# Semaphore hand-off for the first tile's high and low halves of m, between ScalarE, GpSimd, VectorE and TensorE, at the start of the residual and FFN-in phase

A Trainium2 kernel in raw Bass, reviewed for correctness before it was run.

## The reference

~~~python
import math
import jax
import jax.numpy as jnp
from jax import lax
import numpy as np
D_MODEL = 1024
BATCH = 1
SEQ = 1024
DEPTH = 1
GRID_W = 64
CTX_LEN = 256
EPS = 1e-6
ROPE_THETA = 10000.0
Q_BLOCK = 128
BRANCH_WIDTH = D_MODEL // 2
N_BRANCH = 3
DA_HEADS = 4
DA_V_DIM = BRANCH_WIDTH // DA_HEADS
DA_QK_DIM = DA_V_DIM // 2
POOL_WINDOWS = (2, 4, 8, 16)
POOL_GROUPS = 4
POOL_GROUP = BRANCH_WIDTH // POOL_GROUPS
WA_HEAD_DIM = 64
WA_HEADS = BRANCH_WIDTH // WA_HEAD_DIM
WA_KV_HEADS = 2
WA_GROUP = WA_HEADS // WA_KV_HEADS
WA_WINDOW = 128
WA_BLOCK = 128
D_FF = ((8 * D_MODEL + 3 * 256 - 1) // (3 * 256)) * 256
IN_SPLITS = (
    DA_HEADS * 2 * DA_QK_DIM,
    DA_HEADS * 2 * DA_QK_DIM,
    DA_HEADS * DA_V_DIM,
    BRANCH_WIDTH,
    WA_HEADS * WA_HEAD_DIM,
    WA_KV_HEADS * WA_HEAD_DIM,
    WA_KV_HEADS * WA_HEAD_DIM,
    N_BRANCH * D_MODEL,
)
IN_WIDTH = (3 * DA_HEADS * 2 * DA_QK_DIM - DA_HEADS * 2 * DA_QK_DIM + DA_HEADS * DA_V_DIM
            + BRANCH_WIDTH + WA_HEADS * WA_HEAD_DIM + 2 * WA_KV_HEADS * WA_HEAD_DIM
            + N_BRANCH * D_MODEL)
kernel_name = 'hybrid_diffattn_pool_swa_adaln_block'
def rms_norm(x, g):
    xf = x.astype(jnp.float32)
    y = xf * lax.rsqrt(jnp.mean(xf * xf, axis=-1, keepdims=True) + EPS)
    return (y * g.astype(jnp.float32)).astype(x.dtype)
def modulate(x, g, shift, scale):
    return rms_norm(x, g) * (1 + scale) + shift
def axial_rope_tables(n, dim):
    rows = n // GRID_W
    row = jnp.repeat(jnp.arange(rows, dtype=jnp.float32), GRID_W)
    col = jnp.tile(jnp.arange(GRID_W, dtype=jnp.float32), rows)
    n_freq = dim // 4
    inv = ROPE_THETA ** (-jnp.arange(n_freq, dtype=jnp.float32) / n_freq)
    ang = jnp.concatenate([row[:, None] * inv, col[:, None] * inv], axis=-1)
    return jnp.cos(ang), jnp.sin(ang)
def apply_rope(x, cos, sin):
    shp = (cos.shape[0],) + (1,) * (x.ndim - 3) + (cos.shape[1],)
    cs = cos.reshape(shp).astype(x.dtype)
    sn = sin.reshape(shp).astype(x.dtype)
    x1 = x[..., 0::2]
    x2 = x[..., 1::2]
    return jnp.stack([x1 * cs - x2 * sn, x1 * sn + x2 * cs], axis=-1).reshape(x.shape)
def split_mixer_inputs(z):
    b, n = z.shape[:2]
    parts = []
    start = 0
    for w in IN_SPLITS:
        parts.append(z[..., start:start + w])
        start += w
    qa, ka, va, u, qw, kw, vw, gates = parts
    return (qa.reshape(b, n, DA_HEADS, 2, DA_QK_DIM),
            ka.reshape(b, n, DA_HEADS, 2, DA_QK_DIM),
            va.reshape(b, n, DA_HEADS, DA_V_DIM),
            u,
            qw.reshape(b, n, WA_HEADS, WA_HEAD_DIM),
            kw.reshape(b, n, WA_KV_HEADS, WA_HEAD_DIM),
            vw.reshape(b, n, WA_KV_HEADS, WA_HEAD_DIM),
            gates)
def diff_attention(q, k, v, lam, g_sub, lam_init):
    b, nq = q.shape[:2]
    nb = nq // Q_BLOCK
    qb = q.reshape((b, nb, Q_BLOCK) + q.shape[2:]).swapaxes(0, 1)
    scale = DA_QK_DIM ** -0.5
    def one(qblk):
        s = jnp.einsum('bqhsd,bkhsd->bhsqk', qblk, k).astype(jnp.float32) * scale
        p = jax.nn.softmax(s, axis=-1)
        a = p[:, :, 0] - lam * p[:, :, 1]
        return jnp.einsum('bhqk,bkhe->bqhe', a.astype(v.dtype), v)
    o = lax.map(one, qb).swapaxes(0, 1).reshape(b, nq, DA_HEADS, DA_V_DIM)
    o = rms_norm(o, g_sub) * (1 - lam_init)
    return o.reshape(b, nq, DA_HEADS * DA_V_DIM)
def multiscale_pool(u, w_pool, pool_scale):
    b, n, _ = u.shape
    uf = u.reshape(b, n, POOL_GROUPS, POOL_GROUP).astype(jnp.float32)
    csum = jnp.concatenate([jnp.zeros((b, 1, POOL_GROUPS, POOL_GROUP), jnp.float32),
                            lax.cumsum(uf, axis=1)], axis=1)
    w = jnp.array(POOL_WINDOWS, dtype=jnp.int32)
    t = jnp.arange(n, dtype=jnp.int32)[:, None]
    lo = jnp.clip(t - w // 2, 0, n)
    hi = jnp.clip(t + w - w // 2, 0, n)
    grp = jnp.arange(POOL_GROUPS)[None, :]
    wsum = csum[:, hi, grp] - csum[:, lo, grp]
    count = (hi - lo).astype(jnp.float32)[..., None]
    pooled = (wsum / count - uf).astype(u.dtype)
    y = jnp.einsum('bngc,gcd->bngd', pooled, w_pool).reshape(b, n, BRANCH_WIDTH)
    return y * pool_scale
def sink_softmax(s, sink):
    sk = sink.astype(jnp.float32)[:, :, None, None]
    m = jnp.maximum(jnp.max(s, axis=-1, keepdims=True), sk)
    e = jnp.exp(s - m)
    return e / (jnp.sum(e, axis=-1, keepdims=True) + jnp.exp(sk - m))
def window_sink_attention(q, k, v, kc, vc, sink):
    b, n = q.shape[:2]
    nb = n // WA_BLOCK
    pad = ((0, 0), (WA_BLOCK, WA_BLOCK), (0, 0), (0, 0))
    kp = jnp.pad(k, pad)
    vp = jnp.pad(v, pad)
    qb = q.reshape(b, nb, WA_BLOCK, WA_KV_HEADS, WA_GROUP, WA_HEAD_DIM).swapaxes(0, 1)
    sink_g = sink.reshape(WA_KV_HEADS, WA_GROUP)
    scale = WA_HEAD_DIM ** -0.5
    band = 3 * WA_BLOCK
    rel = jnp.arange(band)[None, :] - WA_BLOCK - jnp.arange(WA_BLOCK)[:, None]
    band_ok = jnp.abs(rel) <= WA_WINDOW
    def one(args):
        i, qblk = args
        kb = lax.dynamic_slice_in_dim(kp, i * WA_BLOCK, band, axis=1)
        vb = lax.dynamic_slice_in_dim(vp, i * WA_BLOCK, band, axis=1)
        kpos = (i - 1) * WA_BLOCK + jnp.arange(band)
        ok = band_ok & ((kpos >= 0) & (kpos < n))[None, :]
        s_band = jnp.einsum('bqkgd,bjkd->bkgqj', qblk, kb).astype(jnp.float32) * scale
        s_band = jnp.where(ok, s_band, -jnp.inf)
        s_ctx = jnp.einsum('bqkgd,bjkd->bkgqj', qblk, kc).astype(jnp.float32) * scale
        p = sink_softmax(jnp.concatenate([s_band, s_ctx], axis=-1), sink_g)
        vv = jnp.concatenate([vb, vc], axis=1)
        return jnp.einsum('bkgqj,bjkd->bqkgd', p.astype(v.dtype), vv)
    o = lax.map(one, (jnp.arange(nb, dtype=jnp.int32), qb))
    return o.swapaxes(0, 1).reshape(b, n, WA_HEADS * WA_HEAD_DIM)
def context_sink_attention(q, k, v, sink):
    b, n = q.shape[:2]
    qg = q.reshape(b, n, WA_KV_HEADS, WA_GROUP, WA_HEAD_DIM)
    s = jnp.einsum('bqkgd,bjkd->bkgqj', qg, k).astype(jnp.float32) * WA_HEAD_DIM ** -0.5
    p = sink_softmax(s, sink.reshape(WA_KV_HEADS, WA_GROUP))
    o = jnp.einsum('bkgqj,bjkd->bqkgd', p.astype(v.dtype), v)
    return o.reshape(b, n, WA_HEADS * WA_HEAD_DIM)
def merge_branches(ya, yb, yc, gates, w_branch, w_out):
    b, n = gates.shape[:2]
    g = jax.nn.sigmoid(gates.reshape(b, n, N_BRANCH, D_MODEL))
    m = (g[:, :, 0] * (ya @ w_branch[0]) + g[:, :, 1] * (yb @ w_branch[1])
         + g[:, :, 2] * (yc @ w_branch[2]))
    return m @ w_out
def swiglu(h, w_in, w_out):
    gate, up = jnp.split(h @ w_in, 2, axis=-1)
    return (jax.nn.silu(gate) * up) @ w_out
def setup_inputs(seed: int = 0) -> dict:
    key = jax.random.key(seed)
    ks = jax.random.split(key, 17)
    def nrm(k, shape, s):
        return jax.random.normal(k, shape, jnp.float32) * s
    return {
        'x': nrm(ks[0], (BATCH, SEQ, D_MODEL), 1.0),
        'c': nrm(ks[1], (BATCH, D_MODEL), 1.0),
        'ctx': nrm(ks[2], (BATCH, CTX_LEN, D_MODEL), 1.0),
        'c_ctx': nrm(ks[3], (D_MODEL,), 1.0),
        'w_ada': nrm(ks[4], (DEPTH, D_MODEL, 6 * D_MODEL), 0.5 * D_MODEL ** -0.5),
        'b_ada': nrm(ks[5], (DEPTH, 6 * D_MODEL), 0.02),
        'norm_g': 1.0 + nrm(ks[6], (DEPTH, 4, D_MODEL), 0.02),
        'w_in': nrm(ks[7], (DEPTH, D_MODEL, IN_WIDTH), D_MODEL ** -0.5),
        'da_lambda': nrm(ks[8], (DEPTH, 4, DA_QK_DIM), 0.1),
        'da_subln_g': 1.0 + nrm(ks[9], (DEPTH, DA_V_DIM), 0.02),
        'pool_w': nrm(ks[10], (DEPTH, POOL_GROUPS, POOL_GROUP, POOL_GROUP), POOL_GROUP ** -0.5),
        'pool_scale': 1.0 + nrm(ks[11], (DEPTH, BRANCH_WIDTH), 0.02),
        'wa_sink': nrm(ks[12], (DEPTH, WA_HEADS), 0.5),
        'w_branch': nrm(ks[13], (DEPTH, N_BRANCH, BRANCH_WIDTH, D_MODEL), BRANCH_WIDTH ** -0.5),
        'w_out': nrm(ks[14], (DEPTH, D_MODEL, D_MODEL), D_MODEL ** -0.5),
        'w_ffn_in': nrm(ks[15], (DEPTH, D_MODEL, 2 * D_FF), D_MODEL ** -0.5),
        'w_ffn_out': nrm(ks[16], (DEPTH, D_FF, D_MODEL), D_FF ** -0.5),
    }
def reference(x, c, ctx, c_ctx, w_ada, b_ada, norm_g, w_in, da_lambda, da_subln_g,
              pool_w, pool_scale, wa_sink, w_branch, w_out, w_ffn_in, w_ffn_out):
    n = x.shape[1]
    cos_a, sin_a = axial_rope_tables(n, DA_QK_DIM)
    cos_w, sin_w = axial_rope_tables(n, WA_HEAD_DIM)
    xc = ctx
    for l in range(DEPTH):
        mod_x = jnp.split((jax.nn.silu(c) @ w_ada[l] + b_ada[l])[:, None, :], 6, axis=-1)
        mod_c = jnp.split((jax.nn.silu(c_ctx) @ w_ada[l] + b_ada[l])[None, None, :], 6, axis=-1)
        lam_init = 0.8 - 0.6 * math.exp(-0.3 * l)
        lp = da_lambda[l].astype(jnp.float32)
        lam = jnp.exp(jnp.sum(lp[0] * lp[1])) - jnp.exp(jnp.sum(lp[2] * lp[3])) + lam_init
        hc = modulate(xc, norm_g[l, 0], mod_c[0], mod_c[1])
        qac, kac, vac, uc, qwc, kwc, vwc, gatec = split_mixer_inputs(hc @ w_in[l])
        h = modulate(x, norm_g[l, 0], mod_x[0], mod_x[1])
        qa, ka, va, u, qw, kw, vw, gate = split_mixer_inputs(h @ w_in[l])
        qa = apply_rope(qa, cos_a, sin_a)
        ka = apply_rope(ka, cos_a, sin_a)
        qw = apply_rope(qw, cos_w, sin_w)
        kw = apply_rope(kw, cos_w, sin_w)
        ya = diff_attention(qa, jnp.concatenate([ka, kac], axis=1),
                            jnp.concatenate([va, vac], axis=1), lam, da_subln_g[l], lam_init)
        yb = multiscale_pool(u, pool_w[l], pool_scale[l])
        yc = window_sink_attention(qw, kw, vw, kwc, vwc, wa_sink[l])
        mix = merge_branches(ya, yb, yc, gate, w_branch[l], w_out[l])
        x = x + mod_x[2] * rms_norm(mix, norm_g[l, 1])
        h2 = modulate(x, norm_g[l, 2], mod_x[3], mod_x[4])
        x = x + mod_x[5] * rms_norm(swiglu(h2, w_ffn_in[l], w_ffn_out[l]), norm_g[l, 3])
        if l < DEPTH - 1:
            yac = diff_attention(qac, kac, vac, lam, da_subln_g[l], lam_init)
            ybc = multiscale_pool(uc, pool_w[l], pool_scale[l])
            ycc = context_sink_attention(qwc, kwc, vwc, wa_sink[l])
            mixc = merge_branches(yac, ybc, ycc, gatec, w_branch[l], w_out[l])
            xc = xc + mod_c[2] * rms_norm(mixc, norm_g[l, 1])
            h2c = modulate(xc, norm_g[l, 2], mod_c[3], mod_c[4])
            xc = xc + mod_c[5] * rms_norm(swiglu(h2c, w_ffn_in[l], w_ffn_out[l]), norm_g[l, 3])
    return x
_drawn_inputs = setup_inputs
def setup_inputs(seed=0):
    import zlib
    import numpy as np
    out = dict(_drawn_inputs(seed))
    spreads = {}
    factors = {'norm_g': 4.145, 'da_lambda': 5.024, 'da_subln_g': 8.0, 'pool_scale': 8.0, 'wa_sink': 8.0}
    for name, (base, spread) in spreads.items():
        noise = np.random.default_rng([zlib.crc32(name.encode()), seed]).standard_normal(out[name].shape)
        drawn = base * np.exp(spread * noise) if base else spread * noise
        out[name] = jnp.asarray(drawn.astype(out[name].dtype))
    for name, factor in factors.items():
        out[name] = (out[name] * factor).astype(out[name].dtype)
    return out
~~~

## The kernel before

This version failed with a semaphore race:

~~~text
SemaphoreRace: Activation (I-13739) increments semaphore 203:rs_m_hi from 1 to 2 and is not ordered after DVE (I-14322)'s wait for it >= 1, which can be met by DVE (I-14320) (incremented it to 1) and also by this update: on hardware the wait may pass after either.
~~~

Parts that the change does not touch are left out, as marked.

~~~python
import math
from contextlib import ExitStack
import numpy as np
import concourse.bass as bass
from concourse import mybir
F32 = mybir.dt.float32
F32R = mybir.dt.float32r
BF16 = mybir.dt.bfloat16
ALU = mybir.AluOpType
ACT = mybir.ActivationFunctionType
AX = mybir.AxisListType
P = 128
D = 1024
SEQ = 1024
CTX = 256
TOK = SEQ + CTX
KC = D // P
TL = SEQ // P
TT = TOK // P
HALF = 512
NH = SEQ // HALF
GRID_W = 64
EPS = 1e-6
ROPE_THETA = 10000.0
HD = 64
DA_HEADS = 4
DA_V = 128
WA_HEADS = 8
WA_KV = 2
WA_GROUP = WA_HEADS // WA_KV
BW = 512
BC = BW // P
POOL_WINDOWS = (2, 4, 8, 16)
D_FF = ((8 * D + 3 * 256 - 1) // (3 * 256)) * 256
FC = D_FF // P
LAM_INIT = 0.8 - 0.6 * math.exp(-0.3 * 0)
SCALE = HD ** -0.5
MASKED = -1e30
GW = 3 * P
UNITS = 6
KH = KC // 2
# ... lines 42 to 65 left out
def overlay(nc, skip, name, shape, dtype=F32, side="left"):
    with ExitStack() as held:
        if skip:
            held.enter_context(nc.sbuf_tensor(f"{name}_skip", [P, skip], F32, side=side))
        return held.enter_context(nc.sbuf_tensor(name, shape, dtype, side=side))
def mixer_in(nc, sem, block, banks, io, keep):
    h_hi, h_lo, ident, neg_lam, sub_g = (keep[n] for n in ("h_hi", "h_lo", "ident", "neg_lam", "sub_g"))
    room = keep["room"][:]
    ADA, ADA_BUFS = 2 * KC, 8
    VW = 5 * HD
    PRODUCTS = 7
    UN = [(c, k) for c in range(3) for k in range(KC)]
    CH = [range(0, 4), range(4, 8), range(8, 10)]
    PAIRS = "ggrgrururgrgr" + "g" * 7
    NP = len(PAIRS)
# ... lines 81 to 83 left out
    with ExitStack() as ctx:
        sb = lambda n, s, d=F32: ctx.enter_context(nc.sbuf_tensor(n, s, d))
# ... lines 86 to 121 left out
        MOVING = [B11, T1, T3, B21, T2, B22, T4]
# ... lines 123 to 126 left out
        SWAP = [d ^ 1 for d in range(32)]
        LATE = [14, 15, 16, 17]
# ... lines 129 to 169 left out
        SPREAD = {2: {0: 8, 2: 9, 4: 10, 6: 11}, 3: {0: 12, 2: 13, 4: 14, 6: 15},
# ... lines 171 to 295 left out
        def _(pe):
# ... lines 297 to 309 left out
            BETWEEN = {12: 1, 13: 2, 14: 3, 15: 4}
# ... lines 311 to 368 left out
            BANK = (0, 2, 3, 0, 1, 2, 3)
            ONTO = (3, 5, 6)
# ... lines 371 to 392 left out
        SUMS = {1: 2, 2: 1, 4: 3, 5: 4}
# ... lines 394 to 901 left out
HEAD_DMAS = 7
# ... lines 903 to 923 left out
def diff(nc, sem, block, banks, io, keep):
    psum, ident, neg_lam, o, ss = keep["psum"], keep["ident"], keep["neg_lam"], keep["o"], keep["o_ss"]
    TILES = DA_HEADS * TL
    LAG_TURN, LAG_AV = 2, 3
    COLS = [(0, HALF), (HALF, HALF), (2 * HALF, TOK - 2 * HALF)]
    with ExitStack() as ctx:
        sb = lambda n, s, d=F32: ctx.enter_context(nc.sbuf_tensor(n, s, d))
# ... lines 931 to 943 left out
        PAD = max(POOL_WINDOWS) // 2
        WW = SEQ + 2 * PAD
        G, PIECES, RING_P = len(POOL_WINDOWS), 2 * KC, 3
# ... lines 947 to 962 left out
        RING = ("last", "low", "high")
        KEYS = {"low": range(0, 4), "high": range(4, 8), "last": range(8, TT)}
        STEPS = TILES + LAG_AV
# ... lines 966 to 1012 left out
        def _(pool):
# ... lines 1014 to 1017 left out
            for g, w in enumerate(POOL_WINDOWS):
# ... lines 1019 to 1026 left out
                ch.link(pool.tensor_tensor(other[:, 0:SEQ], other[:, 0:SEQ], upad[:, PAD:PAD + SEQ], ALU.subtract))
                pool.sem_inc(u_used, 1)
                ch.link(pool.tensor_copy(pooled_hi[:, g, :], other[:, 0:SEQ]))
                ch.link(pool.tensor_tensor(pooled_lo[:, g, :], other[:, 0:SEQ], pooled_hi[:, g, :].bitcast(F32), ALU.subtract))
# ... lines 1031 to 1043 left out
        def _(pe):
# ... lines 1045 to 1075 left out
            for i in range(STEPS):
# ... lines 1077 to 1079 left out
                if t >= 0:
# ... lines 1081 to 1085 left out
                    if t >= 1:
# ... lines 1087 to 1091 left out
                        pe.wait_ge(av_done, t)
                        pe.sem_inc(turned[b], 1)
                    else:
                        mm.then_inc(turned[b], 1)
# ... lines 1096 to 1100 left out
        def _(act):
            def exp(i, s):
                N = i
# ... lines 1104 to 1114 left out
            def copy_last(i):
# ... lines 1116 to 1128 left out
                else:
                    act.wait_ge(o_ready, t)
                    act.sem_inc(free[b], 1)
            def square(t):
                act.wait_ge(o_ready, t + 1)
                act.wait_ge(sq_done, t + 1)
                act.activation(junk[:], o[:, t:t + 1, :].rearrange("p a n -> p (a n)"), ACT.Square,
                               accum_out=ss[:, t:t + 1]).then_inc(sq_done, 1)
            act.sem_inc(sq_done, 1)
            for s in range(2):
                act.sem_inc(exp_done[s], 1)
            for i in range(STEPS):
                if i < TILES:
# ... lines 1142 to 1156 left out
        def _(v):
# ... lines 1158 to 1175 left out
            for b in range(2):
                v.sem_inc(free[b], 1)
            v.sem_inc(a_ready, 2)
            ch = Chain(v, dve)
            for i in range(STEPS):
# ... lines 1181 to 1194 left out
def window(nc, sem, block, banks, io, keep):
    psum, ident, y_hi, y_lo = keep["psum"], keep["ident"], keep["y_hi"], keep["y_lo"]
    o_da, ss, sub_g = keep["o"], keep["o_ss"], keep["sub_g"]
    KU = 2 * TL
    UN = WA_KV * KU
    BAND = 3 * P
    KEYS = CTX + BAND
    GROUPS = 2 * BC
    DA_STEPS = [9 + 3 * g for g in range(GROUPS)]
    POOL_STEPS = [7 + 3 * g for g in range(GROUPS)]
    ROW_STEPS = (4, 4, 5, 5)
    with ExitStack() as ctx:
        sb = lambda n, s, d=F32: ctx.enter_context(nc.sbuf_tensor(n, s, d))
# ... lines 1208 to 1248 left out
        STEPS = UN + 3
        COND_STEPS = (0, 1)
# ... lines 1251 to 1281 left out
        def _(sp):
# ... lines 1283 to 1286 left out
            sp.wait_ge(*att["cleared"])
            sp.sem_inc(passed, 1)
            load_v(0, v_in)
            for done in ("products", "last_out", "squares"):
# ... lines 1291 to 1315 left out
        def _(pe):
# ... lines 1317 to 1401 left out
            pe.wait_ge(*att["cleared"])
            pe.sem_inc(passed, 1)
            for i in range(STEPS):
                if i < UN:
# ... lines 1406 to 1435 left out
        def _(act):
# ... lines 1437 to 1460 left out
            def row_copy(n):
# ... lines 1462 to 1467 left out
                act.wait_ge(sums_read, n + 1)
                act.sem_inc(free[b], 1)
            def da_hi(g):
                b, used = slot("da", g)
# ... lines 1472 to 1478 left out
            act.wait_ge(*att["cleared"])
            act.sem_inc(passed, 1)
            for done in att["exps"]:
                act.wait_ge(*done[0])
            for s in range(2):
                act.sem_inc(exp_done[s], 1)
            act.wait_ge(*att["last_out"])
            for b in range(4):
                act.sem_inc(free[b], 1)
            for i in range(STEPS):
                if i < UN:
# ... lines 1490 to 1512 left out
        def _(pool):
# ... lines 1514 to 1517 left out
            for i, out in enumerate((gate_row[:], late_row)):
                pool.wait_ge(sums_read, 2 * i + 2)
                ch.link(pool.tensor_tensor(out, out, row_in_sb[2 * i], ALU.add))
                ch.link(pool.tensor_tensor(out, out, row_in_sb[2 * i + 1], ALU.mult))
            pool.sem_inc(late_ready, 1)
            pool.wait_ge(pw_in, 16)
            pool.tensor_copy(pw_hi[:], pw[:]).then_inc(pw_ready, 1)
# ... lines 1525 to 1535 left out
        def _(v):
# ... lines 1537 to 1555 left out
            def output(u):
# ... lines 1557 to 1562 left out
                v.wait_ge(o_ready, u + 1)
                v.sem_inc(free[b], 1)
            def copy_out(u, part):
                b, used = slot("turn", u, part)
# ... lines 1567 to 1590 left out
            v.wait_ge(*att["cleared"])
            v.sem_inc(passed, 1)
            v.memset(one[:], 1.0).then_inc(one_ready, 1)
            for i in range(STEPS):
# ... lines 1595 to 1658 left out
def merge(nc, sem, block, banks, io, keep):
    y_hi, y_lo, m = keep["y_hi"], keep["y_lo"], keep["m"]
    psum, first, done = keep["psum"], keep["merge_first"], keep["branches"]
    with ExitStack() as ctx:
        sb = lambda n, s, d=F32: ctx.enter_context(nc.sbuf_tensor(n, s, d))
# ... lines 1664 to 1745 left out
def residual_ffn_in(nc, sem, block, banks, io, keep):
    psum, ident, m, h2, b1_hi, b1_lo = (keep[n] for n in ("psum", "ident", "m", "h2", "b1_hi", "b1_lo"))
    A2, B2, row = keep["A2"], keep["B2"], keep["gate_row"]
    FH = TL // 2
    PRODUCTS = 7
    LAST = TL - 1
    stage = keep["stage"]
    with ExitStack() as ctx:
        sb = lambda n, s, d=F32: ctx.enter_context(nc.sbuf_tensor(n, s, d))
        w_in = keep["o_in"] + [sem(f"rs_w_in{j}") for j in range(2, 6)]
        before, passed, m_first = keep["merge"], sem("rs_passed"), sem("rs_m_first")
        FIRST = (0, 1, 5, 6, 2, 3, 4, 7)
        PLACE = {0: 0, 1: 1, 5: 2, 6: 3, 2: 4, 3: 5, 4: 0, 7: 1}
        chunk_at = lambda k: FIRST.index(k) + 1
        with ExitStack() as first:
            fb = lambda n, s, d=F32: first.enter_context(nc.sbuf_tensor(n, s, d))
# ... lines 1762 to 1764 left out
            ss, rs = fb("o_ss", [P, 2, 2]), fb("o_rs", [P, 2, 2])
        m_hi, m_lo = keep["cut_hi"], keep["cut_lo"]
        w_raw = [w[:] for w in stage] + [keep["o_raw"][:, j, :] for j in range(4)]
        x_in, x_out = ([sem(f"rs_{n}{j}") for j in range(2)] for n in ("x_in", "x_out"))
        w_hi_ready, w_lo_ready, m_hi_ready, m_lo_ready = (sem(f"rs_{n}") for n in ("w_hi", "w_lo", "m_hi", "m_lo"))
        acc_done, ss_ready, mean_ready, root_ready, taken = (sem(f"rs_{n}") for n in ("acc", "ss", "mean", "root", "taken"))
        x_ready, xn_ready, turned, full_ready, h_ready, sums_done, dve = (
# ... lines 1772 to 1780 left out
        i_in = keep["i_in"]
        f_hi = [m_hi[0][:, 0:KH], own_hi[:, 0], own_hi[:, 1], m_hi[0][:, KH:KC], m_hi[1][:, 0:KH], m_hi[1][:, KH:KC], own_hi[:, 2]]
        f_lo = [m_lo[0][:, 0:KH], own_lo[:, 0], own_lo[:, 1], m_lo[0][:, KH:KC], m_lo[1][:, 0:KH], m_lo[1][:, KH:KC], own_lo[:, 2]]
        parts = keep["m_parts"]
# ... lines 1785 to 1787 left out
        MOVING = [b11_part, t1_part, t3_part, b21_part, t2_part, b22_part, t4_part]
# ... lines 1789 to 1826 left out
        def _(sp):
            sp.wait_ge(*before["cleared"])
            sp.sem_inc(passed, 1)
            sp.wait_ge(*before["branch0"])
            for k in FIRST[2:]:
# ... lines 1832 to 1882 left out
        def _(pe):
            BANK = (0, 2, 3, 0, 1, 2, 3)
            ONTO = (3, 5, 6)
# ... lines 1886 to 1901 left out
            pe.wait_ge(*before["cleared"])
            pe.sem_inc(passed, 1)
            for t in range(TL):
                if t == 0:
                    pe.wait_ge(m_first, 2)
                else:
                    pe.wait_ge(m_lo_ready, t + 1)
# ... lines 1909 to 1912 left out
                for k in FIRST if t == 0 else range(KC):
# ... lines 1914 to 1917 left out
                    for n in range(NH):
                        mm = parts_product(pe, banks[2 * (t % 2) + n], (m_hi[t % 2][:, k, :], m_lo[t % 2][:, k, :]),
                                           (w_hi[:, k, n * HALF:(n + 1) * HALF], w_lo[:, k, n * HALF:(n + 1) * HALF]),
                                           k == 0, k == KC - 1)
# ... lines 1922 to 1946 left out
            pe.wait_ge(w0_lo, w0_at(6))
            pe.wait_ge(z_ready, 1)
            product(6, 0, lambda k: pe.wait_ge(t_lo_ready[T4], k + 1)).then_inc(prod0, 1)
            pe.wait_ge(w0_lo, w0_at(5))
            product(5, 0, lambda k: pe.wait_ge(t_lo_ready[B22], k + 1)).then_inc(prod0, 1)
            pe.wait_ge(prod0, PRODUCTS)
            pe.sem_inc(prod_done, PRODUCTS + 1)
            pe.wait_ge(full_ready, KC * TL)
            def step(p, q):
                for i in range(1 if q == 1 else 0, PRODUCTS):
                    pe.wait_ge(fw_lo_ready, p * PRODUCTS + i + 1)
                    if i == 0:
                        pe.wait_ge(f_ready, p * 2 + 2)
                    if i == 3:
                        pe.wait_ge(t1_ready, p + 1)
                    if i == 5:
                        pe.wait_ge(z_ready, p + 1)
                    product(i, q).then_inc(prod_done, 1)
            step(1, 1)
            step(2, 2)
            with pe.Fori(1, FC // 2 - 1) as it:
                for j in range(2):
                    step(it * 2 + (1 + j), 3 + j)
            step(FC - 1, FC - 1)
        @block.scalar
        def _(act):
            def cut_m(t):
                if t >= 2:
                    act.wait_ge(acc_done, t - 1)
                act.activation(m_hi[t % 2][:], m[:, :, t * P:(t + 1) * P], ACT.Copy).then_inc(m_hi_ready, 1)
            def square(t):
                act.wait_ge(acc_done, t + 1)
                if t:
                    act.wait_ge(ss_ready, 2 * t)
                act.activation(junk[:], psum[:, 2 * (t % 2) * HALF:2 * (t % 2 + 1) * HALF], ACT.Square,
                               accum_out=ss[:, t % 2, 0:1]).then_inc(ss_ready, 1)
                act.wait_ge(mean_ready, 2 * t + 1)
                act.activation(rs[:, t % 2, 0:1], ss[:, t % 2, 0:1], ACT.Sqrt).then_inc(root_ready, 1)
            def square_x(t):
                act.wait_ge(x_ready, t + 1)
                act.wait_ge(ss_ready, 2 * t + 1)
                act.activation(junk[:], x[t % 2][:], ACT.Square, accum_out=ss[:, t % 2, 1:2]).then_inc(ss_ready, 1)
                act.wait_ge(mean_ready, 2 * t + 2)
                act.activation(rs[:, t % 2, 1:2], ss[:, t % 2, 1:2], ACT.Sqrt).then_inc(root_ready, 1)
            def modulate(t, first=0, end=KC):
                act.wait_ge(turned, t + 1)
                for k in range(first, end):
                    act.activation(h2[:, k, t * P:(t + 1) * P], turned_x(t, k), ACT.Identity, scale=A2[:, k:k + 1],
                                   bias=B2[:, k:k + 1]).then_inc(full_ready, 1)
            def cut_ff():
                act.wait_ge(acc_done, LAST)
                act.wait_ge(i_in[0], 32)
                act.activation(m_hi[0][:], raw[0][0], ACT.Copy).then_inc(m_hi_ready, 1)
            def t1_hi(t):
                if t == FH:
                    act.wait_ge(m_lo_ready, TL)
                act.wait_ge(sums_done, 2 * (t - FH) + 1)
                act.activation(t1_part[0][:, :, first_half(t)], h2[:, 0:KH, first_half(t)], ACT.Copy).then_inc(part_hi, 1)
            def t3_hi(t):
                act.wait_ge(sums_done, 2 * (t - FH) + 2)
                act.activation(t3_part[0][:, :, first_half(t)], h2[:, 0:KH, second_half(t)], ACT.Copy).then_inc(part_hi, 1)
            def first_weight_hi(i):
                if sums(i):
                    act.wait_ge(s_ready, sums(i))
                act.activation(f_hi[i], source(0, i), ACT.Copy).then_inc(w0_hi, 1)
            def weight_hi(p, q, i):
                n = p * PRODUCTS + i
                if i == 0:
                    act.wait_ge(i_in[q % 2], (p - q % 2) * 16 + 32)
                if sums(i):
                    act.wait_ge(s_ready, p * 4 + sums(i))
                if q == 1:
                    act.wait_ge(prod0, prod0_at(i))
                else:
                    act.wait_ge(prod_done, n - PRODUCTS + 1)
                act.activation(f_hi[i], source(q, i), ACT.Copy).then_inc(fw_hi_ready, 1)
            def t_part_hi(n, ks, at):
                act.activation(t_hi[:, n, ks, at], src[n][:, ks, at], ACT.Copy).then_inc(t_hi_ready[n], 1)
            act.wait_ge(*before["cleared"])
            act.sem_inc(passed, 1)
            act.wait_ge(*before["branch2"])
            for k in FIRST:
                if k == FIRST[2]:
                    act.wait_ge(*before["branch0"])
                    act.wait_ge(*before["early_rows"])
                    act.activation(m_hi[0][:, 0:KC - 1, :], m[:, 0:KC - 1, 0:P], ACT.Copy).then_inc(m_first, 1)
                if k == KC - 1:
                    act.wait_ge(*before["products"])
                act.wait_ge(w_in[PLACE[k]], 16 if k in FIRST[:6] else 32)
                act.activation(w_hi[:, k, :], w_raw[PLACE[k]], ACT.Copy).then_inc(w_hi_ready, 1)
            act.wait_ge(*before["rows"])
            cut_m(1)
            for t in range(LAST):
                square(t)
                if t + 2 < TL:
                    cut_m(t + 2)
                elif t + 2 == TL:
                    cut_ff()
                if t:
                    modulate(t - 1)
                square_x(t)
                if FH <= t - 1:
                    t1_hi(t - 1)
                    t3_hi(t - 1)
            act.wait_ge(chunk_done, 2)
            first_weight_hi(6)
            first_weight_hi(1)
            first_weight_hi(2)
            square(LAST)
            first_weight_hi(4)
            first_weight_hi(5)
            modulate(LAST - 1, 0, 5)
            square_x(LAST)
            act.sem_inc(fw_hi_ready, PRODUCTS)
            weight_hi(1, 1, 0)
            modulate(LAST - 1, 5, KC)
            t1_hi(LAST - 1)
            act.wait_ge(t2_sum, 2)
            t_part_hi(T2, slice(0, KH), slice(0, HALF // 2))
            t3_hi(LAST - 1)
            def first_product(p, q):
                act.wait_ge(prod_done, p * PRODUCTS + 1)
                act.wait_ge(u2_ready, p)
                act.activation(t1, banks[4 * (q % 2)], ACT.Copy).then_inc(t1_ready, 1)
            def second_product(p, q):
                if q:
                    act.wait_ge(prod_done, p * PRODUCTS + 2)
                    act.wait_ge(f_ready, p * 2 + 4)
                else:
                    act.wait_ge(prod0, prod0_at(1))
                    for j in range(2):
                        act.wait_ge(x_out[j], 16 * TL // 2)
                act.activation(z[:], banks[4 * (q % 2) + 2], ACT.Copy).then_inc(p5_ready, 1)
            def silu(p, q, n):
                if n == 0 and q:
                    act.wait_ge(prod_done, p * PRODUCTS + 4)
                elif n == 0:
                    act.wait_ge(prod0, prod0_at(3))
                else:
                    act.wait_ge(fx_ready, p + 1)
                if q:
                    act.wait_ge(f_ready, p * 2 + 3 + n)
                act.activation(g[n][:], banks[4 * (q % 2)] if n == 0 else fx[:], ACT.Silu).then_inc(silu_ready, 1)
            def step(p, q):
                first_product(p, q)
                if q == FC - 1:
                    second_product(p, q)
                    act.wait_ge(*keep["ffn"]["three"])
                    early["act"](act, 0)
                    silu(p, q, 0)
                    early["act"](act, 1)
                    silu(p, q, 1)
                    return
                weight_hi(p + 1, q + 1, 0)
                weight_hi(p + 1, q + 1, 1)
                second_product(p, q)
                weight_hi(p + 1, q + 1, 2)
                silu(p, q, 0)
                weight_hi(p + 1, q + 1, 3)
                weight_hi(p + 1, q + 1, 4)
                silu(p, q, 1)
                weight_hi(p + 1, q + 1, 5)
                weight_hi(p + 1, q + 1, 6)
            every, far = slice(0, KH), slice(HALF // 2, HALF)
            modulate(LAST, 0, KC // 2)
            t1_hi(LAST)
            t3_hi(LAST)
            act.wait_ge(t2_sum, 3)
            t_part_hi(T2, every, far)
            t_part_hi(B22, slice(0, 2), slice(0, HALF))
            second_product(0, 0)
            act.wait_ge(t4_sum, 3)
            for k in range(KH):
                t_part_hi(T4, k, slice(0, HALF))
            t_part_hi(B22, slice(2, KH), slice(0, HALF))
            weight_hi(1, 1, 1)
            weight_hi(1, 1, 2)
            weight_hi(1, 1, 3)
            weight_hi(1, 1, 4)
            silu(0, 0, 0)
            weight_hi(1, 1, 5)
# ... lines 2128 to 2131 left out
        def _(pool):
            def cut_m(t):
                pool.wait_ge(m_hi_ready, t + 1)
                nc.gpsimd.tensor_tensor(m_lo[t % 2][:], m[:, :, t * P:(t + 1) * P], m_hi[t % 2][:].bitcast(F32),
                                        ALU.subtract).then_inc(m_lo_ready, 1)
            def half_sums(t):
# ... lines 2138 to 2142 left out
                if t == LAST - 1:
                    pool.sem_inc(fw_lo_ready, PRODUCTS)
                    weight_lo(1, 1, 0)
                pool.wait_ge(sums_done, 2 * (t - FH) + 1)
# ... lines 2147 to 2157 left out
                    .then_inc(done, 1)
            def step(p, q):
                if q == FC - 1:
                    early["pool"](pool, 0)
                    early["pool"](pool, 1)
                    return
                for i in range(PRODUCTS):
                    weight_lo(p + 1, q + 1, i)
            def weight_low(k):
                pool.wait_ge(w_hi_ready, chunk_at(k))
                pool.wait_ge(w_lo_ready, chunk_at(k) - 1)
                pool.tensor_tensor(w_lo[:, k, :], w_raw[PLACE[k]], w_hi[:, k, :].bitcast(F32), ALU.subtract).then_inc(w_lo_ready, 1)
            pool.sem_inc(passed, 1)
            pool.wait_ge(*before["tile6"])
            weight_low(0)
            weight_low(1)
            pool.wait_ge(m_first, 1)
            pool.tensor_tensor(m_lo[0][:, 0:KC - 1, :], m[:, 0:KC - 1, 0:P], m_hi[0][:, 0:KC - 1, :].bitcast(F32),
                               ALU.subtract).then_inc(m_first, 1)
            pool.wait_ge(*before["early_rows"])
            weight_low(5)
            weight_low(6)
            pool.wait_ge(m_lo_ready, 1)
            for t in range(1, TL):
                cut_m(t)
            half_sums(FH)
            pool.wait_ge(m_hi_ready, TL + 1)
            nc.gpsimd.tensor_tensor(m_lo[0][:], raw[0][0], m_hi[0][:].bitcast(F32), ALU.subtract).then_inc(m_lo_ready, 1)
            half_sums(FH + 1)
            for n, part, whole in ((0, t1_part, first_half), (1, t3_part, second_half)):
                pool.wait_ge(part_hi, 2 + n + 1)
                pool.wait_ge(part_lo, 2 + n)
                pool.tensor_tensor(part[1][:, :, first_half(FH + 1)], h2[:, 0:KH, whole(FH + 1)],
                                   part[0][:, :, first_half(FH + 1)].bitcast(F32), ALU.subtract).then_inc(part_lo, 1)
            pool.wait_ge(chunk_done, 4)
            for i in W0:
                first_weight_lo(i)
            half_sums(FH + 2)
            t_part_lo(T2, slice(0, KH), slice(0, HALF // 2), 1, t_lo_ready[T2])
            for k in range(KH):
                t_part_lo(B22, k, slice(0, HALF), k // 2 + 1, t_lo_ready[B22])
            for i in range(1, PRODUCTS):
                weight_lo(1, 1, i)
            pairs(pool, step)
        @block.vector
        def _(v):
            ch = Chain(v, dve)
            def h_parts(t):
                v.wait_ge(full_ready, KC * (t + 1))
                at = (slice(None), slice(None), slice(t * P, (t + 1) * P))
                ch.link(v.tensor_copy(b1_hi[at], h2[at]))
                v.tensor_tensor(b1_lo[at], h2[at], b1_hi[at].bitcast(F32), ALU.subtract).then_inc(h_ready, 1)
            def part_lower(t, n):
                a = first_half(t)
                part, whole = ((t1_part, h2[:, 0:KH, a]), (t3_part, h2[:, 0:KH, second_half(t)]))[n]
                v.wait_ge(part_hi, 2 * (t - FH) + n + 1)
                v.tensor_tensor(part[1][:, :, a], whole, part[0][:, :, a].bitcast(F32), ALU.subtract).then_inc(part_lo, 1)
            def second_sum(at, beyond, count):
                v.tensor_tensor(src[T2][:, :, at], h2[:, KH:KC, beyond], src[T2][:, :, at], ALU.subtract).then_inc(t2_sum, 1)
            def fourth_sum(at, count):
                v.wait_ge(t2_sum, count)
                v.tensor_tensor(src[T4][:, :, at], src[T4][:, :, at], src[T2][:, :, at], ALU.subtract).then_inc(t4_sum, 1)
            def s13(p, q):
                gate, up = raw[q % 2]
                v.wait_ge(i_in[q % 2], (p - q % 2) * 16 + 32)
                if q == 1:
                    v.wait_ge(w0_lo, w0_at(2))
                elif q:
                    v.wait_ge(fw_lo_ready, p * PRODUCTS - 4)
                else:
                    v.wait_ge(chunk_done, 1)
                v.tensor_tensor(s3[:], gate[:, 0:KH], up[:, 0:KH], ALU.subtract).then_inc(s_ready, 1)
                v.wait_ge(s_ready, p * 4 + 1)
                v.tensor_tensor(up[:, 0:KH], up[:, 0:KH], up[:, KH:KC], ALU.add).then_inc(s_ready, 1)
            def s2(p, q):
                gate, up = raw[q % 2]
                if q:
                    v.wait_ge(fw_lo_ready, p * PRODUCTS + 1)
                else:
                    v.wait_ge(m_lo_ready, TL + 1)
                v.wait_ge(s_ready, p * 4 + 2)
                v.tensor_tensor(gate[:, 0:KH], up[:, 0:KH], gate[:, 0:KH], ALU.subtract).then_inc(s_ready, 1)
            def s4(p, q):
                gate, up = raw[q % 2]
                if q:
                    v.wait_ge(fw_lo_ready, p * PRODUCTS + 4)
                v.wait_ge(s_ready, p * 4 + 3)
                v.tensor_tensor(gate[:, KH:KC], gate[:, KH:KC], gate[:, 0:KH], ALU.subtract).then_inc(s_ready, 1)
            v.wait_ge(*before["cleared"])
            v.sem_inc(passed, 1)
            v.tensor_copy(m_hi[0][:, KC - 1, :], m[:, KC - 1, 0:P]).then_inc(m_hi_ready, 1)
            v.wait_ge(m_hi_ready, 1)
            v.tensor_tensor(m_lo[0][:, KC - 1, :], m[:, KC - 1, 0:P], m_hi[0][:, KC - 1, :].bitcast(F32), ALU.subtract)\
             .then_inc(m_lo_ready, 1)
            for k in FIRST[4:]:
                v.wait_ge(w_hi_ready, chunk_at(k))
                v.wait_ge(w_lo_ready, chunk_at(k) - 1)
                v.tensor_tensor(w_lo[:, k, :], w_raw[PLACE[k]], w_hi[:, k, :].bitcast(F32), ALU.subtract).then_inc(w_lo_ready, 1)
            for t in range(TL):
                acc = psum[:, 2 * (t % 2) * HALF:2 * (t % 2 + 1) * HALF]
                root = lambda i: rs[:, t % 2, i:i + 1]
                v.wait_ge(ss_ready, 2 * t + 1)
                v.tensor_scalar(ss[:, t % 2, 0:1], ss[:, t % 2, 0:1], 1.0 / D, EPS, ALU.mult, ALU.add).then_inc(mean_ready, 1)
                v.wait_ge(root_ready, 2 * t + 1)
                ch.link(v.reciprocal(root(0), root(0)))
                if t:
                    v.wait_ge(turned, t)
                ch.link(v.scalar_tensor_tensor(out=xn[:], in0=acc, scalar=root(0), in1=row[:], op0=ALU.mult, op1=ALU.mult))
                v.sem_inc(taken, 1)
                v.wait_ge(x_in[t % 2], 16 * (t // 2 + 1))
                v.tensor_tensor(x[t % 2][:], x[t % 2][:], xn[:], ALU.add).then_inc(x_ready, 1)
                if t == LAST:
                    v.wait_ge(prod0, prod0_at(0))
                    v.tensor_copy(t1, banks[0]).then_inc(t1_ready, 1)
                v.wait_ge(ss_ready, 2 * t + 2)
                v.tensor_scalar(ss[:, t % 2, 1:2], ss[:, t % 2, 1:2], 1.0 / D, EPS, ALU.mult, ALU.add).then_inc(mean_ready, 1)
                v.wait_ge(root_ready, 2 * t + 2)
                ch.link(v.reciprocal(root(1), root(1)))
                v.wait_ge(x_ready, t + 1)
                v.tensor_scalar(xn[:], x[t % 2][:], root(1), None, ALU.mult).then_inc(xn_ready, 1)
                if 1 <= t <= FH:
                    h_parts(t - 1)
                if t == LAST - 1:
                    s13(0, 0)
                    s2(0, 0)
                    s4(0, 0)
                if FH <= t - 1 < LAST - 1:
                    a = t - 1 - FH
                    if t < LAST - 1:
                        for n in range(2):
                            part_lower(t - 1, n)
                    v.wait_ge(part_lo, 2 * a + 1)
                    v.wait_ge(h_ready, FH)
                    second_sum(first_half(t - 1), second_half(t - 1), a)
                    fourth_sum(first_half(t - 1), a + 1)
            s13(1, 1)
            far, beyond = slice(HALF // 2, HALF), slice(SEQ - HALF // 2, SEQ)
            v.wait_ge(part_lo, 4)
            part_lower(LAST - 1, 0)
            v.wait_ge(turned, TL)
            for k in range(KC // 2, KC):
                v.tensor_scalar(h2[:, k, LAST * P:TL * P], turned_x(LAST, k), A2[:, k:k + 1], B2[:, k:k + 1], ALU.mult,
                                ALU.add).then_inc(full_ready, 1)
            a, b = first_half(LAST), second_half(LAST)
            v.wait_ge(full_ready, KC * TL)
            v.wait_ge(sums_done, 2 * (FH - 1))
            v.tensor_tensor(h2[:, 0:KH, a], h2[:, 0:KH, b], h2[:, 0:KH, a], ALU.subtract).then_inc(sums_done, 1)
            v.wait_ge(sums_done, 2 * FH - 1)
            v.tensor_tensor(h2[:, 0:KH, b], h2[:, KH:KC, b], h2[:, 0:KH, b], ALU.subtract).then_inc(sums_done, 1)
            part_lower(LAST - 1, 1)
            part_lower(LAST, 0)
            part_lower(LAST, 1)
            v.wait_ge(part_lo, 2 * FH - 1)
            second_sum(far, beyond, FH)
            fourth_sum(far, FH - 1)
            def t_part_lo(n, ks, at, hi, done):
                v.wait_ge(t_hi_ready[n], hi)
                v.tensor_tensor(t_lo[:, n, ks, at], src[n][:, ks, at], t_hi[:, n, ks, at].bitcast(F32), ALU.subtract).then_inc(done, 1)
            for n in range(2):
                t_part_lo(T2, slice(2 * n, 2 * n + 2), far, 2, t2b_lo_ready)
            for j in range(2):
                v.wait_ge(x_out[j], 16 * TL // 2)
            t_part_lo(T4, 0, slice(0, HALF), 1, t_lo_ready[T4])
            t_part_lo(T4, 1, slice(0, HALF), 2, t_lo_ready[T4])
            def read_early(p, q):
                b = 4 * (q % 2)
                if q:
                    v.wait_ge(prod_done, p * PRODUCTS + 3)
                else:
                    v.wait_ge(prod0, prod0_at(2))
                v.wait_ge(p5_ready, p + 1)
                v.tensor_tensor(z[:], z[:], banks[b + 3], ALU.add).then_inc(z_ready, 1)
            def shared(p, q):
                if q:
                    v.wait_ge(prod_done, p * PRODUCTS + 5)
                else:
                    v.wait_ge(prod0, prod0_at(4))
                v.wait_ge(t1_ready, p + 1)
                v.tensor_tensor(u2, banks[4 * (q % 2) + 1], t1, ALU.add).then_inc(u2_ready, 1)
            def finish(p, q, ch):
                b, o = 4 * (q % 2), out[q % 2]
                v.wait_ge(u2_ready, p + 1)
# ... lines 2340 to 2355 left out
            def step(p, q):
# ... lines 2357 to 2369 left out
                finish(p, q, ch)
            v.sem_inc(f_ready, 4)
            read_early(0, 0)
            t_part_lo(T4, 2, slice(0, HALF), 3, t_lo_ready[T4])
# ... lines 2374 to 2380 left out
def ffn_out_buffers(nc, sem, io, keep):
    with ExitStack() as ctx:
        sb = lambda n, s, d=F32: ctx.enter_context(nc.sbuf_tensor(n, s, d))
        T, BUFS = 4, 4
# ... lines 2385 to 2387 left out
    T_HI = KC * HALF
# ... lines 2389 to 2416 left out
def ffn_out(nc, sem, block, banks, io, keep):
    psum, f_raw, f_in, w_raw, w_in = keep["psum"], keep["f_raw"], keep["f_in"], keep["stage"], keep["u_in"]
    T = 4
    BUFS = 4
    HEAD = 2
    LOOP = (FC - 4 - HEAD) // BUFS
    with ExitStack() as ctx:
# ... lines 2424 to 2492 left out
        def _(pe):
# ... lines 2494 to 2500 left out
            def step(c, k, q):
# ... lines 2502 to 2506 left out
                if q == FC - 2:
# ... lines 2508 to 2512 left out
                    pe.wait_ge(acc_done, (c + 1) * T)
                    pe.sem_inc(acc_k, 2)
                    return
                for t in range(T):
# ... lines 2517 to 2525 left out
        def _(act):
            def cut(c, k, q):
                s, j = place(c, k, q)
                S = q + c * FC
# ... lines 2530 to 2534 left out
            def norms(c):
                for t in range(T):
# ... lines 2537 to 2543 left out
                    act.activation(ss[:, n:n + 1], ss[:, n:n + 1], ACT.Sqrt).then_inc(root_ready, 1)
            act.sem_inc(acc_k, BUFS)
            halves(act, cut, norms)
        @block.gpsimd
# ... lines 2548 to 2585 left out
def tables():
# ... lines 2587 to 2589 left out
    col = np.tile(np.arange(GRID_W, dtype=f), rows)
# ... lines 2591 to 2596 left out
    turn = lambda a: np.ascontiguousarray(np.tile(a.T, (2, 1)))
# ... lines 2598 to 2630 left out
SCRATCH = {"qk": [13, 2, P, TOK], "u": [BC, P, SEQ], "late": [P, 2 * D], "vals": [DA_HEADS + 1, TT, P, P],
           "gates": [3, KC, P, SEQ], "f": [FC, P, SEQ], "x_mid": [TL, P, D], "late_row": [1, D]}
def program(nc, io, upto=99):
    with ExitStack() as ctx:
        lasting = lambda name: ctx.enter_context(nc.semaphore(name))
        taken = []
        def sem(name):
            taken.append(nc.alloc_semaphore(name=name))
            return taken[-1]
        tensor = lambda stack, n, s, d=F32, side="left": stack.enter_context(nc.sbuf_tensor(n, s, d, side=side))
        psum = ctx.enter_context(nc.psum_tensor("psum", [P, 8 * HALF], F32))
# ... lines 2642 to 2647 left out
        ROOM = 2 * SEQ + 4 * TOK + TT * P
# ... lines 2649 to 2724 left out
def kernel(**inputs):
# ... lines 2726 to 2730 left out
    io = {k: nc.dram_tensor(f"in_{k}", a.shape, mybir.dt.from_np(a.dtype), kind="ExternalInput").ap()
          for k, a in laid.items()}
    for k, shape in SCRATCH.items():
        io[k] = nc.dram_tensor(f"{k}_dram", shape, F32, kind="Internal").ap()
    io["out"] = nc.dram_tensor("out", [SEQ, D], F32, kind="ExternalOutput").ap()
# ... lines 2736 to 2739 left out
~~~

## The change

The first 128-column tile of `m` is split into a high part and a low part by three engines. ScalarE and GpSimd split chunks 0 to 6 as soon as the early rows exist, and VectorE splits the last chunk. The change moves VectorE's high-part completion from `m_hi_ready` to `m_first` and has VectorE wait for all three completions there. ScalarE itself supplies the first count of `m_hi_ready`, so that semaphore is raised by one engine only and its later thresholds stay the same.

~~~diff
--- before.py
+++ after.py
@@ -2033,8 +2033,9 @@
                 if k == KC - 1:
                     act.wait_ge(*before["products"])
                 act.wait_ge(w_in[PLACE[k]], 16 if k in FIRST[:6] else 32)
                 act.activation(w_hi[:, k, :], w_raw[PLACE[k]], ACT.Copy).then_inc(w_hi_ready, 1)
+            act.sem_inc(m_hi_ready, 1)
             act.wait_ge(*before["rows"])
             cut_m(1)
             for t in range(LAST):
                 square(t)
@@ -2244,10 +2245,10 @@
                 v.wait_ge(s_ready, p * 4 + 3)
                 v.tensor_tensor(gate[:, KH:KC], gate[:, KH:KC], gate[:, 0:KH], ALU.subtract).then_inc(s_ready, 1)
             v.wait_ge(*before["cleared"])
             v.sem_inc(passed, 1)
-            v.tensor_copy(m_hi[0][:, KC - 1, :], m[:, KC - 1, 0:P]).then_inc(m_hi_ready, 1)
-            v.wait_ge(m_hi_ready, 1)
+            v.tensor_copy(m_hi[0][:, KC - 1, :], m[:, KC - 1, 0:P]).then_inc(m_first, 1)
+            v.wait_ge(m_first, 3)
             v.tensor_tensor(m_lo[0][:, KC - 1, :], m[:, KC - 1, 0:P], m_hi[0][:, KC - 1, :].bitcast(F32), ALU.subtract)\
              .then_inc(m_lo_ready, 1)
             for k in FIRST[4:]:
                 v.wait_ge(w_hi_ready, chunk_at(k))
~~~

## The check

The check is the build for the chip, then a run in the instruction-level simulator with its race detector on. The run must end, and the outputs must be finite and agree with the reference within bounds. The ways it can end:

A. it passes
B. a data race: two accesses to the same memory (SBUF, PSUM or DRAM) that nothing orders, a PSUM bank conflict among them
C. a semaphore race: a wait that different increments can meet, or an increment or clear that is not ordered with a wait and can change what the wait sees
D. deadlock or hang: instructions wait on each other for ever, whether the build finds the cycle, the simulator stops, or the run times out
E. NaN or inf turns up in an output or on the way
F. wrong values: finite, but they differ from the reference by more than the check allows
G. a read of memory that was never written or still holds another tile's data, or an access out of bounds
H. the build refuses the kernel: no space, an operand or instruction that the hardware rules do not allow, or a check of the builder such as low-precision accumulation
I. the chip stops the program with an error

## The review, before the run

**`m_hi_ready`.** VectorE no longer raises it. ScalarE's `act.sem_inc(m_hi_ready, 1)` gives 1, `cut_m(1)` gives 2, and so on up to `cut_m(7)` at 8 and `cut_ff` at 9. GpSimd's waits are `t + 1` for t from 1 to 7, then `TL + 1` = 9. The counts match and all increments come from ScalarE in program order. The reported race on `m_hi_ready` is gone.

**`m_lo_ready`.** VectorE raises it to 1. GpSimd executes `pool.wait_ge(m_lo_ready, 1)` before `cut_m(1)`, so 2 and later are ordered after 1. Safe.

**`m_first`, the semaphore that gains a third producer.** It now has three increments:
- ScalarE's copy of `m_hi[0][:, 0:KC - 1, :]`, after `early_rows`.
- GpSimd's subtract into `m_lo[0][:, 0:KC - 1, :]`, after `pool.wait_ge(m_first, 1)`.
- VectorE's copy `m_hi[0][:, KC - 1, :]`, after `before["cleared"]` and VectorE's own earlier work.

It has three waits: GpSimd for 1, TensorE for 2 (`pe.wait_ge(m_first, 2)`), and VectorE for 3.

The wait for 3 is sound. Only three increments exist, so 3 means all of them, VectorE's own included.

The wait for 1 is not sound. Before the change only ScalarE could take the count from 0 to 1, because GpSimd's increment follows its own wait. Now VectorE's copy can do it. Its visible gates are `v.wait_ge(*before["cleared"])` and program order, and neither waits on ScalarE's `m_first` copy or on GpSimd passing its wait. If VectorE arrives first, GpSimd reads `m_hi[0][:, 0:KC - 1, :]` before ScalarE has written it.

The wait for 2 has the same fault. The intended pair is ScalarE plus GpSimd, but ScalarE plus VectorE also makes 2. TensorE could then read `m_lo[0]` chunks 0 and 1 while GpSimd is still writing them. The threshold of 2 was not changed. Raising it to 3 would repair TensorE's wait but not GpSimd's wait for 1.

An order might come indirectly. VectorE's last merge work may depend on TensorE's merge products, but those precede TensorE's residual-phase wait in TensorE's program order. They cannot put VectorE's increment after that wait. Nothing shown makes VectorE depend on GpSimd's residual-phase wait either; VectorE's first such dependence is `v.wait_ge(m_first, 3)`, which follows its own increment.

Favourable timing does not help. If ScalarE and GpSimd finish first, VectorE's increment from 2 to 3 is still unordered after both waits. This is the form of the earlier report: an increment not ordered after a wait that it could also have met.

**Deadlock.** VectorE's wait for 3 needs GpSimd's subtract. That needs `weight_low(0)`, `weight_low(1)` and ScalarE's copy. ScalarE needs only merge signals, weight DMAs and earlier casts at that point. None needs VectorE's residual-phase work, so there is no cycle.

**Weight chunks.** `w_hi_ready` and `w_lo_ready` are untouched. GpSimd handles chunks 0, 1, 5, 6 and VectorE handles `FIRST[4:]` = 2, 3, 4, 7, each guarded by `chunk_at(k) - 1`. The counts run 1 to 8 in order.

**Data, shapes, numerics.** The expressions, slices and dtypes are unchanged. VectorE's own read-after-write on chunk 7 is covered by the wait for 3. No new buffer is allocated and no operand rule is affected.

**Least trust:** `v.tensor_copy(...).then_inc(m_first, 1)` beside `pool.wait_ge(m_first, 1)` and `pe.wait_ge(m_first, 2)`. A data race is the alternative first report, if a wait really passes on the wrong increment in the simulated timing.

Chances: A 4%, B 5%, C 87%, D 1%, E 0.5%, F 1%, G 1%, H 0.4%, I 0.1%.

Forecast: C

## The result

The version failed with a semaphore race.

~~~text
SemaphoreRace: DVE (I-14321) increments semaphore 196:rs_m_first from 2 to 3 and is not ordered after Pool (I-14157)'s wait for it >= 1, which can be met by Activation (I-13724) (incremented it to 1) and also by this update: on hardware the wait may pass after either.
~~~

## The repair

A later version passed the same check. Against the failing version:

~~~diff
--- before.py
+++ after.py
@@ -2240,20 +2240,19 @@
                 v.tensor_tensor(gate[:, 0:KH], up[:, 0:KH], gate[:, 0:KH], ALU.subtract).then_inc(s_ready, 1)
             def s4(p, q):
                 gate, up = raw[q % 2]
                 if q:
                     v.wait_ge(fw_lo_ready, p * PRODUCTS + 4)
                 v.wait_ge(s_ready, p * 4 + 3)
                 v.tensor_tensor(gate[:, KH:KC], gate[:, KH:KC], gate[:, 0:KH], ALU.subtract).then_inc(s_ready, 1)
             v.wait_ge(*before["cleared"])
             v.sem_inc(passed, 1)
-            v.tensor_copy(m_hi[0][:, KC - 1, :], m[:, KC - 1, 0:P]).then_inc(m_first, 1)
-            v.wait_ge(m_first, 3)
+            ch.link(v.tensor_copy(m_hi[0][:, KC - 1, :], m[:, KC - 1, 0:P]))
             v.tensor_tensor(m_lo[0][:, KC - 1, :], m[:, KC - 1, 0:P], m_hi[0][:, KC - 1, :].bitcast(F32), ALU.subtract)\
              .then_inc(m_lo_ready, 1)
             for k in FIRST[4:]:
                 v.wait_ge(w_hi_ready, chunk_at(k))
                 v.wait_ge(w_lo_ready, chunk_at(k) - 1)
                 v.tensor_tensor(w_lo[:, k, :], w_raw[PLACE[k]], w_hi[:, k, :].bitcast(F32), ALU.subtract).then_inc(w_lo_ready, 1)
             for t in range(TL):
                 acc = psum[:, 2 * (t % 2) * HALF:2 * (t % 2 + 1) * HALF]
                 root = lambda i: rs[:, t % 2, i:i + 1]
~~~

## Why

The fault is VectorE's new increment, `v.tensor_copy(m_hi[0][:, KC - 1, :], m[:, KC - 1, 0:P]).then_inc(m_first, 1)`. It landed on a semaphore whose low thresholds already had a fixed meaning.

Before the change the visible code raised `m_first` twice, in a forced order. ScalarE's copy of chunks 0 to 6 took it to 1. GpSimd waited for that with `pool.wait_ge(m_first, 1)`, subtracted, and took it to 2. So 1 meant "ScalarE has written `m_hi[0]` chunks 0 to 6" and 2 meant "GpSimd has written the matching `m_lo[0]` chunks". TensorE's `pe.wait_ge(m_first, 2)` relied on the second meaning.

VectorE's third increment has only `v.wait_ge(*before["cleared"])` and VectorE's earlier program order in front of it. Neither is shown to follow GpSimd's wait. VectorE's own `v.wait_ge(m_first, 3)` comes after the increment, so it orders only what follows.

The message then reads off directly. In the simulated run ScalarE raised the count to 1, and VectorE later raised it from 2 to 3. The increment from 1 to 2 must be GpSimd's, since it is the only other one shown. Nothing orders VectorE's increment after GpSimd's wait for 1, so on another timing VectorE could be the one to satisfy that wait.

TensorE's wait for 2 is open in the same way: ScalarE plus VectorE also make 2. The message names only the GpSimd wait, so whether the tool would also report TensorE's wait is not shown.

The new `act.sem_inc(m_hi_ready, 1)` is not part of this fault. Moving VectorE's increment and wait off `m_hi_ready` removed the earlier report's cause; this line makes up the missing count and leaves ScalarE as the only visible producer of `m_hi_ready`. GpSimd's waits of 2 to 9 still fit: one from the `sem_inc`, seven from `cut_m(1)` to `cut_m(7)`, one from `cut_ff`. The repair keeps that line.

The repair changes two lines. Dropping `.then_inc(m_first, 1)` from VectorE's copy removes the fault, because `m_first` is again raised only by ScalarE and then by GpSimd. Dropping `v.wait_ge(m_first, 3)` is then necessary, since the increments shown add up to 2.

`ch.link(...)` takes over the one ordering VectorE needs: its subtract reads the chunk that its own preceding copy wrote. The body of `Chain` is left out. It is built as `Chain(v, dve)`, so it presumably orders the two through the private semaphore `dve`, and the passing run agrees. The wait for 3 had been stronger than needed, as the subtract touches only chunk 7 and uses nothing from ScalarE's or GpSimd's chunks.

This is a cure, not a silencing: the ambiguous increment no longer exists. The last chunk is still announced to other engines by `.then_inc(m_lo_ready, 1)` on the subtract, which GpSimd awaits with `pool.wait_ge(m_lo_ready, 1)`. How TensorE waits for the last chunk of tile 0 lies in omitted lines.

The evidence does not settle whether VectorE would ever arrive first in practice. In this run it arrived last.

## On a chip

It could do harm: the Trainium skill's "Trainium Architecture — The Big Picture" says that engines run in parallel and synchronise only through semaphores. If VectorE arrived first, GpSimd could subtract an `m_hi[0]` that ScalarE had not yet written, and TensorE could likewise read an unfinished `m_lo[0]`; the likely outcome is wrong values without an error. That reading rests on the code, and whether the timing occurs on a chip is not run.

## The review in hindsight

The forecast was right, and so was the named cause. The deciding step was to ask of each threshold which increments could reach it, not only whether the total matched: "Before the change only ScalarE could take the count from 0 to 1, because GpSimd's increment follows its own wait. Now VectorE's copy can do it." The tool names the same wait and the same increment.

Two further steps held up. The review accepted the wait for 3 as sound because it covers all increments, and still looked at the lower waits. It also noted that friendly timing does not help, since "VectorE's increment from 2 to 3 is still unordered after both waits"; the run reported exactly an increment from 2 to 3. That is why the semaphore race outweighed a data race in the forecast.

The remark that raising TensorE's threshold to 3 would not repair GpSimd's wait was also correct. The review did not add that VectorE's subtract needs nothing from the other two engines, which is what lets the repair take VectorE off `m_first` altogether.

## What to carry to other kernels

When an increment moves to an existing semaphore, list every wait on that semaphore and ask which subsets of increments can meet each threshold. A wait for the full total may be sound while the smaller waits have become ambiguous. A run in which the new increment happens last does not clear it: the detector asks whether an order is enforced. Where the dependence is only between two instructions of one engine, order them on a semaphore private to that engine and leave the shared count alone.
